# A change to a kernel

A Trainium2 kernel in raw Bass. Each change is traced through the code before it is run; then its result is given, and at the end why.

## The inputs

From the reference program:

~~~python
D_MODEL = 1024
BATCH = 1
SEQ = 128
DEPTH = 2
DEC_BATCH = 1
DEC_SEQ = 512
PAST_LEN = 128
GRID_W = 64
N_AB_LAYERS = (DEPTH + 1) // 2
N_CD_LAYERS = DEPTH // 2
MIX_WIDTH = D_MODEL
HEAD_DIM = 64
ROPE_THETA = 10000.0
RMS_EPS = 1e-6
Q_BLOCK = 128
CONV_W = 4
CONV_LEFT = 2
CONV_RIGHT = CONV_W - 1 - CONV_LEFT
LRU_WIDTH = MIX_WIDTH // 2
LRU_BLOCKS = 8
LRU_BW = LRU_WIDTH // LRU_BLOCKS
LRU_C = 8.0
DIFF_HEADS = (MIX_WIDTH // 2) // (2 * HEAD_DIM)
DIFF_QK = DIFF_HEADS * 2 * HEAD_DIM
DIFF_V = DIFF_HEADS * 2 * HEAD_DIM
IN_AB = 2 * LRU_WIDTH + 2 * DIFF_QK + DIFF_V
DELTA_HEADS = 4
DELTA_DK = (MIX_WIDTH // 2) // DELTA_HEADS
DELTA_DV = DELTA_DK
DELTA_WIDTH = DELTA_HEADS * DELTA_DV
DELTA_CONV_CH = 2 * DELTA_HEADS * DELTA_DK + DELTA_WIDTH
DELTA_CHUNK = 64
GQA_HEADS = (MIX_WIDTH // 2) // HEAD_DIM
GQA_KV_HEADS = 2
GQA_GROUP = GQA_HEADS // GQA_KV_HEADS
GQA_WIDTH = GQA_HEADS * HEAD_DIM
N_EXPERTS = 16
EC_CAPACITY_FACTOR = 2
EXPERT_FF = D_MODEL // 2
~~~

The reference program's inputs, by name, type and shape:

~~~text
x_prompt: float32 [1, 128, 1024]
x_sample: float32 [1, 512, 1024]
state_lru: float32 [1, 1, 2, 512]
cache_diff_k: float32 [1, 1, 128, 4, 2, 64]
cache_diff_v: float32 [1, 1, 128, 4, 128]
state_delta: float32 [1, 1, 2, 4, 128, 128]
cache_gqa_k: float32 [1, 1, 128, 2, 64]
cache_gqa_v: float32 [1, 1, 128, 2, 64]
c: float32 [1, 1024]
c_ctx: float32 [1024]
norm1_g: float32 [2, 1024]
norm2_g: float32 [2, 1024]
w_mod: float32 [2, 1024, 6144]
b_mod: float32 [2, 6144]
w_in_ab: float32 [1, 1024, 2560]
lru_conv_w: float32 [1, 4, 512]
lru_conv_b: float32 [1, 512]
lru_wa: float32 [1, 2, 8, 64, 64]
lru_ba: float32 [1, 2, 512]
lru_wi: float32 [1, 2, 8, 64, 64]
lru_bi: float32 [1, 2, 512]
lru_lam: float32 [1, 2, 512]
diff_q_gain: float32 [1, 64]
diff_k_gain: float32 [1, 64]
diff_lam: float32 [1, 4, 64]
diff_sub_gain: float32 [1, 128]
w_in_cd: float32 [1, 1024, 2832]
delta_conv_w: float32 [1, 4, 1536]
delta_a_log: float32 [1, 2, 4]
delta_dt_bias: float32 [1, 2, 4]
delta_norm_g: float32 [1, 128]
gqa_q_gain: float32 [1, 64]
gqa_k_gain: float32 [1, 64]
w_out: float32 [2, 1024, 1024]
router_w: float32 [2, 1024, 16]
exp_w1: float32 [2, 16, 1024, 512]
exp_w3: float32 [2, 16, 1024, 512]
exp_w2: float32 [2, 16, 512, 1024]
~~~

## The kernel

This version passes the check below. Parts that the changes do not touch are left out, as marked.

~~~python
from contextlib import ExitStack
import concourse.bass as bass
from concourse import mybir
F32 = mybir.dt.float32
U32 = mybir.dt.uint32
ACT = mybir.ActivationFunctionType
ALU = mybir.AluOpType
AX_X = mybir.AxisListType.X
P = 128
D = 1024
KD = D // P
NS, NP = 512, 128
T = NS + NP
NT = T // P
ST = NS // P
HD = 64
PADW = NS + NP + 6
PS0, PP0 = 2, NS + 5
UW = PADW - 3
UP0 = NS + 3
NE, CAPS, CAPP = 16, 64, 16
CAP = CAPS + CAPP
FF = 512
FT = FF // P
# ... lines 25 to 28 left out
WHOLE = ("ident", "ones", "cum0", "cum1", "block")
BLOCKS = ["ident", "neg0", "neg1"] + [f"level{e}{s}" for e in range(2) for s in range(6)]
# ... lines 31 to 33 left out
        self.of = {}
        self.next = 0
    def add(self, name, pair=None):
# ... lines 37 to 40 left out
        self.of[name] = (pair, self.uses[pair])
# ... lines 42 to 49 left out
def build(nc, io, outs):
    with ExitStack() as ctx:
# ... lines 52 to 54 left out
        def S(name):
            if name not in sems:
                sems[name] = ctx.enter_context(nc.semaphore("s_" + name))
            return sems[name]
        PSUM = ctx.enter_context(nc.psum_tensor("pairs", [P, 4, 1024], F32))
# ... lines 60 to 80 left out
        strips = sb("strips", [P, NE])
        sm = sb("sm", [P, 640])
        AR = 23480
        arena = sb("arena", [P, AR])
        C = {n: cst[:, i, :] for i, n in enumerate(WHOLE)}
        C64 = {n: cst64[:, i, :] for i, n in enumerate(BLOCKS)}
        ident, ones = C["ident"], C["ones"]
        def ar(off, *shape):
            n = 1
            for x in shape:
                n *= x
            assert off + n <= AR, (off, n)
            v = arena[:, off:off + n]
            if len(shape) == 2:
                v = v.rearrange("p (a b) -> p a b", b=shape[1])
            elif len(shape) == 3:
                v = v.rearrange("p (a b c) -> p a b c", b=shape[1], c=shape[2])
            return v
# ... lines 99 to 106 left out
        hs = sm[:, 0:8]
        nlam = sm[:, 8:9]
        hba, hbi = sm[:, 16:24], sm[:, 24:32]
        spt = sm[:, 32:112]
        stl = sm[:, 112:120]
        smx = sm[:, 120:160]
# ... lines 113 to 116 left out
        ssq = sm[:, 160:200]
        sps = sm[:, 200:208]
        anl = sm[:, 208:216]
# ... lines 120 to 130 left out
        def filled(eng, name):
            pair, n = units.of[name]
            eng.wait_ge(pair_full[pair], n)
            return PSUM[:, pair, :]
        def release(ins, name):
            ins.then_inc(pair_free[units.of[name][0]], 1)
        def emptied(eng, name):
            pair, n = units.of[name]
            eng.wait_ge(pair_free[pair], n)
# ... lines 140 to 175 left out
        for l in range(2):
# ... lines 177 to 183 left out
            for s in range(6):
                slot_uses[s] += NE // 2
# ... lines 186 to 222 left out
        def setup_late_dma(act):
# ... lines 224 to 237 left out
            for l in range(2):
                act.dma_start(wr[:, l, :, 0:NE], io["router_w"][l].rearrange("(k p) e -> p k e", p=P)).then_inc(q, 16)
        wg = ar(10000, 16, P).rearrange("p (q c) m -> p q c m", c=4)
        def setup_gates_dma(act):
            q = S("late_here")
            for r in range(2):
                for i, w in enumerate(("lru_wa", "lru_wi")):
                    for half in range(2):
                        src = io[w][0, r].rearrange("(t h) c d -> h c t d", h=2)[half]
                        act.dma_start(wg[64 * half:64 * half + 64, 2 * r + i, :, 64 * half:64 * half + 64],
                                      src).then_inc(q, 16)
        LATE_ALL = 16 * (19 + 8)
        def setup_pe(pe):
            pe.wait_ge(S("cols_here"), 16 * 3)
            ps = take(pe, "cols")
            pe.transpose(ps[:, 0:P], ar(6000, 128), ident)
            finish(pe.transpose(ps[:, 512:628], ar(6200, 128)[0:116, :], ident[0:116, 0:116]), "cols")
# ... lines 255 to 257 left out
        def keep_busy(pe, ps, n):
            for _ in range(n):
                pe.matmul(ps[:, 0:512], ident, cst[:, 0:4, :].rearrange("p a b -> p (a b)"), start=True, stop=True)
        def flip_in_pe(pe, tag):
            for k in range(KD):
                ps = take(pe, (tag, k))
                for t in range(NT):
                    last = pe.transpose(ps[:, t * P:t * P + P], rows[:, t, k * P:k * P + P], ident)
                finish(last, (tag, k))
        def mark(v):
            return v.memset(smx[:, 36:37], 0.0)
        def copy(eng, dst, src):
            return eng.activation(dst, src, ACT.Copy) if eng is nc.scalar else eng.tensor_copy(dst, src)
        def flip_in_read(eng, tag, part):
            for k in range(part, KD, 2):
                release(copy(eng, xT[:, k, :], filled(eng, (tag, k))[:, 0:T]), (tag, k))
# ... lines 274 to 288 left out
        negl = sm[:, 216:224]
# ... lines 290 to 303 left out
        def setup_dve(v, step):
# ... lines 305 to 310 left out
            release(v.tensor_copy(cA[:, :], ps[:, 0:P]), "cols")
            v.tensor_reduce(strips[:, :], ident.rearrange("p (q r) -> p r q", r=32)[:, 0:NE, :], AX_X, ALU.add)
            flip_in_read(v, "x_in", 1)
        def setup_late_dve(v, step):
# ... lines 315 to 327 left out
            step(v.tensor_tensor(sps[:, 4:5], sps[:, 3:4], sps[:, 2:3], ALU.subtract))
# ... lines 329 to 332 left out
        def setup_pool(g):
            g.wait_ge(S("zeroed"), 1)
            filled(g, ("mod_rows", 3))
            for half, tiles in enumerate((slice(0, 2), slice(2, NT))):
# ... lines 337 to 340 left out
        modsum = sm[:, 616:624]
# ... lines 342 to 356 left out
        def mod_turn_pe(pe, i, pair=None):
# ... lines 358 to 360 left out
            for f in range(4):
                last = pe.transpose(ps[:, f * P:f * P + P], mrow[i % 2][:, f * P:f * P + P], ident)
            finish(last, u)
        def mod_act(act, i):
# ... lines 365 to 367 left out
            release(copy(act, mrow[i % 2], filled(act, u)[:, 0:512]), u)
# ... lines 369 to 380 left out
        def late_mod_turn(pe, i, row):
# ... lines 382 to 384 left out
            for f in range(4):
                last = pe.transpose(ps[:, f * P:f * P + P], row[:, f * P:f * P + P], ident)
# ... lines 387 to 392 left out
        def late_mod_dve(v, step, i):
            u = ("late_turn", i)
            mod_sums(v, step, i, b_filled(v, u))
            b_release(mark(v), u)
        def mod_sums(v, step, i, ps):
            _, l, m, h = all_mods[i]
            c0 = 8 * m + 4 * h
# ... lines 400 to 402 left out
            b = cA[:, 32 + 48 * l + c0:32 + 48 * l + c0 + 4].unsqueeze(2).broadcast_to((P, 4, 2))
            step(v.tensor_tensor(modt[:, l, c0:c0 + 4, :], sums, b, ALU.add))
# ... lines 405 to 410 left out
        def mod_keep_act(act, i):
            u = ("mod", i)
            ps = filled(act, u)[:, 0:512].rearrange("p (f q r) -> p f q r", q=4, r=32)[:, :, :, 0:2]
            release(act.activation(mod_raw(i), ps, ACT.Copy), u)
        def mod_kept_dve(v, step, i):
            _, l, m, h = all_mods[i]
            emptied(v, ("mod", i))
            c0 = 8 * m + 4 * h
            sums = modsum.rearrange("p (f g) -> p f g", g=2)
            step(v.tensor_reduce(sums, mod_raw(i).rearrange("p f q r -> p f r q"), AX_X, ALU.add))
            b = cA[:, 32 + 48 * l + c0:32 + 48 * l + c0 + 4].unsqueeze(2).broadcast_to((P, 4, 2))
            step(v.tensor_tensor(modt[:, l, c0:c0 + 4, :], sums, b, ALU.add))
# ... lines 423 to 427 left out
        def mod_dve(v, step, i):
            _, l, m, h = all_mods[i]
            u = ("mod", i)
            c0 = 8 * m + 4 * h
# ... lines 432 to 436 left out
            b = cA[:, 32 + 48 * l + c0:32 + 48 * l + c0 + 4].unsqueeze(2).broadcast_to((P, 4, 2))
            if i == 0:
                emptied(v, "cols")
            release(v.tensor_tensor(modt[:, l, c0:c0 + 4, :], sums, b, ALU.add), u)
# ... lines 441 to 453 left out
        seg = ((0, NS), (NS, T))
# ... lines 455 to 467 left out
        root5 = sm[:, 9:14]
        diag5 = ar(20000, T)
        def norm_spread_pe(pe, l, n):
# ... lines 471 to 473 left out
            pe.matmul(ps[:, 0:NS], ones, diag5[:, 0:NS], start=True, stop=True)
            finish(pe.matmul(ps[:, NS:T], ones, diag5[:, NS:T], start=True, stop=True), u)
        def norm_spread_act(act, l, n):
            u = ("nrb", l, n)
            release(copy(act, rstd, filled(act, u)[:, 0:T]), u)
# ... lines 479 to 501 left out
        def norm_root_act(act, l, n):
            ps = filled(act, ("nrm", l, n))
            release(act.activation(root5, ps[:, 0:NT], ACT.Sqrt, scale=1.0 / D, bias=1e-6), ("nrm", l, n))
            if (l, n) == (0, 1):
                mod_act(act, 14)
        def norm_shift_act(act, l, n):
            for k in H_ACT:
                normed(act, l, n, k)
                for g in range(2):
                    a, b = seg[g]
# ... lines 512 to 520 left out
        def norm_rstd_dve(v, step, l, n):
            emptied(v, ("nrm", l, n))
            step(v.reciprocal(root5, root5))
            v.tensor_tensor(diag5.rearrange("p (t c) -> p t c", c=P), ident.unsqueeze(1).broadcast_to((P, NT, P)),
                            root5.unsqueeze(2).broadcast_to((P, NT, P)), ALU.mult).then_inc(S("n_diag"), 1)
        def norm_scale_dve(v, l, n):
            def shifted(k):
                normed(v, l, n, k)
                for g in range(2):
                    a, b = seg[g]
# ... lines 531 to 543 left out
        def proj_T_one(pe, l, c, f):
# ... lines 545 to 549 left out
            if l == 0 and c == 0 and f == 0:
                for k in range(KD):
                    h_here(pe, l, 0, k)
                    pe.matmul(ps[:, 0:NS], lhs(k), hT[:, k, 0:NS], start=(k == 0), stop=(k == KD - 1))
                    last = pe.matmul(ps[:, NS:T], lhs(k), hT[:, k, NS:T], start=(k == 0), stop=(k == KD - 1))
                finish(last, u)
                return
            mmk(pe, ps[:, 0:NS], lhs, lambda k: hT[:, k, 0:NS])
            finish(mmk(pe, ps[:, NS:T], lhs, lambda k: hT[:, k, NS:T]), u)
# ... lines 559 to 583 left out
        def read_T_one(eng, l, c, dst, f, padded):
            u = ("pT", l, c, f)
            ps = filled(eng, u)
            if padded:
                copy(eng, dst[:, f, PS0:PS0 + NS], ps[:, 0:NS]).then_inc(S("pad_evac" + str(f % 2)), 1)
                release(copy(eng, dst[:, f, PP0:PP0 + NP], ps[:, NS:T]), u)
            else:
                release(copy(eng, dst[:, f, :], ps[:, 0:T]), u)
# ... lines 592 to 595 left out
        def read_R_one(eng, l, c, dst, tp):
# ... lines 597 to 600 left out
            release(copy(eng, dst[:, 2 * tp:2 * tp + m, :], ps.rearrange("p (a b) -> p a b", a=2)[:, 0:m, 0:n]), u)
# ... lines 602 to 609 left out
        def pads_dve(v, step, pad):
            step(v.memset(pad[:, :, 0:2], 0.0))
            step(v.memset(pad[:, :, PS0 + NS:PP0], 0.0))
            step(v.memset(pad[:, :, PADW - 1:PADW], 0.0))
        def conv_dve(v, step, out, src, w, b):
            if b is None:
                step(v.tensor_scalar(out, src[:, 0:UW], w(0), None, ALU.mult))
            else:
                step(v.tensor_scalar(out, src[:, 0:UW], w(0), b, ALU.mult, ALU.add))
            for tap in range(1, 4):
                ins = v.scalar_tensor_tensor(out=out, in0=src[:, tap:tap + UW], scalar=w(tap), in1=out,
# ... lines 621 to 624 left out
        def gates_pe(pe, i):
# ... lines 626 to 629 left out
            for q in (2 * (i % 2), 2 * (i % 2) + 1):
                u = ("gate", ct, q)
                ps = take(pe, u)
                pe.matmul(ps[:, 0:NS], wg[:, q, ct, :], uT[:, ct, 0:NS], start=True, stop=True)
                finish(pe.matmul(ps[:, NS:UW], wg[:, q, ct, :], uT[:, ct, NS:UW], start=True, stop=True), u)
        def lru_gates_act(act, step, i):
# ... lines 636 to 642 left out
            release(act.activation(tr, filled(act, ("gate", ct, 2 * d))[:, 0:UW], ACT.Tanh, scale=0.5,
                                   bias=hba[:, c8:c8 + 1]), ("gate", ct, 2 * d))
            release(act.activation(ti, filled(act, ("gate", ct, 2 * d + 1))[:, 0:UW], ACT.Tanh, scale=0.5,
# ... lines 646 to 796 left out
        def lru_scan_dve(v, step, j):
# ... lines 798 to 803 left out
            r = slice(None, None, 1 if d == 0 else -1)
            step(v.tensor_tensor_scan(h[:, 0:NS][:, r], a[:, 0:NS][:, r], ti[:, 0:NS][:, r],
# ... lines 806 to 811 left out
            if d == 1:
                step(v.tensor_tensor(uT[:, ct, 0:NS], hfb[0][:, 0:NS], hfb[1][:, 0:NS], ALU.add))
                step(v.tensor_tensor(uT[:, ct, NS:T], hfb[0][:, UP0:UW], hfb[1][:, UP0:UW], ALU.add))
        pscr = ar(19728, NT * 8, HD)
        oscr = ar(19728, 512)
        def rope_dve(v, step, x, nh, scr):
# ... lines 818 to 821 left out
            for t in range(ST):
# ... lines 823 to 828 left out
                v.tensor_tensor(x1[:, t], a, b, ALU.subtract)
# ... lines 830 to 840 left out
        def hn_act(act, src, scr, eps_scale, ss):
            hn_count[0] += 1
            k = hn_count[0]
            act.activation(scr, src, ACT.Square).then_inc(S("hn_sq"), 1)
# ... lines 845 to 864 left out
        def o_apply(v, step, x, rs, gain, gate_rows=None):
            x4 = x.rearrange("p (h d) -> p h d", d=P)
            step(v.tensor_tensor(x4, x4, rs.unsqueeze(2).broadcast_to((P, 4, P)), ALU.mult))
            ins = v.tensor_tensor(x4, x4, gain.unsqueeze(1).broadcast_to((P, 4, P)), ALU.mult)
            if gate_rows is not None:
                step(ins)
                ins = v.tensor_tensor(x, x, gate_rows, ALU.mult)
# ... lines 872 to 879 left out
        def diff_act(act, step):
            act.wait_ge(S("y_first"), 4)
            for h in range(4):
                release(copy(act, kT[:, h, :], filled(act, ("kT", h))[:, 0:768]), ("kT", h))
            def exps(i, c):
# ... lines 885 to 889 left out
                release(act.activation(pb[i % 2][:, c, 0:n], filled(act, u)[:, 0:n], ACT.Exp,
                                       bias=nmax(i, c), accum_out=psum_of(i, c)), u)
            def dy_read(t):
                u = ("dyT", t)
                release(copy(act, hT[:, 4:8, t * P:t * P + P],
                             filled(act, u)[:, 0:512].rearrange("p (h c) -> p h c", c=P)), u)
            def turned(i):
# ... lines 897 to 900 left out
                release(copy(act, aT[i % 2][:, 0:n], filled(act, u)[:, 0:n]), u)
            for i in range(len(ITS) + 4):
                if i < len(ITS):
                    exps(i, 0)
                if 0 <= i - 2 < len(ITS):
                    turned(i - 2)
# ... lines 907 to 924 left out
        def diff_rows_dve(v, step, j):
# ... lines 926 to 930 left out
            mark(v).then_inc(S(("dq_done", "cache_k_ready")[j]), 1)
            rope_dve(v, step, x[:, 0:ST], 8, ar(2584, 2048))
            if j:
                mark(v).then_inc(S("qk_rows"), 1)
        def diff_dve(v, step):
# ... lines 936 to 938 left out
            for h in range(4):
                release(v.tensor_copy(qT[:, h, :], filled(v, ("qT", h))[:, 0:T]), ("qT", h))
# ... lines 941 to 955 left out
            def rows_out(i):
                t, h = ITS[i]
                release(v.tensor_scalar(osb[:, t, h * P:h * P + P], filled(v, ("do", i))[:, 0:P], rsum(i), None,
# ... lines 959 to 981 left out
        def diff_pe(pe):
# ... lines 983 to 986 left out
            for h in range(4):
                u = ("kT", h)
                ps = take(pe, u)
                c = slice(h * P, h * P + P)
                pe.transpose(ps[:, 0:P], dk_c[:, c], ident)
                for t in range(NT):
                    last = pe.transpose(ps[:, (t + 1) * P:(t + 2) * P], kr[:, t, c], ident)
# ... lines 994 to 996 left out
                for t in range(NT):
                    last = pe.transpose(ps[:, t * P:t * P + P], qr[:, t, c], ident)
# ... lines 999 to 1025 left out
            def dy_turn(t):
# ... lines 1027 to 1029 left out
                for h in range(4):
                    last = pe.transpose(ps[:, h * P:h * P + P], osb[:, t, h * P:h * P + P], ident)
                finish(last, u)
            def turn(i):
# ... lines 1034 to 1036 left out
                for j in range(NT if ITS[i][0] < ST else 1):
                    last = pe.transpose(ps[:, j * P:j * P + P], pb[i % 2][:, 0, j * P:j * P + P], ident)
# ... lines 1039 to 1041 left out
            for i in range(len(ITS) + 3):
                if i < len(ITS):
                    scores(i, 0)
                if 0 <= i - 2 < len(ITS):
                    turn(i - 2)
                if i < 2:
                    keep_busy(pe, PSUM[:, 2, :], 3 if i == 0 else 2)
                if i < len(ITS):
                    scores(i, 1)
                if 0 <= i - 3 < len(ITS):
                    rows(i - 3)
            keep_busy(pe, bank_of(7), 3)
            for t in range(NT):
                dy_turn(t)
        def layer0_outputs(g):
            g.wait_ge(S("cache_k_ready"), 1)
            g.dma_start(outs["new_cache_diff_k"].rearrange("a b t h c d -> t (a b h c d)"), kr[:, ST, :])\
                .then_inc(S("caches"), 16)
            for tp in range(3):
                emptied(g, ("pR", 0, 4, tp))
            g.dma_start(outs["new_cache_diff_v"].rearrange("a b t h d -> t (a b h d)"), vr[:, ST, :])\
                .then_inc(S("caches"), 16)
            g.wait_ge(S("y_first"), 4)
            with nc.allow_non_contiguous_dma(reason="a small state"):
                g.dma_start(outs["new_state_lru"][0, 0].rearrange("r (c p) -> p (r c)", p=P), stl)\
                    .then_inc(S("caches"), 16)
        def out_pe(pe, l):
            if l == 0:
                pe.wait_ge(S("y_here"), 4)
                for t in range(NT):
                    emptied(pe, ("dyT", t))
            else:
                layer1_ready(pe)
            for c in range(2):
                w = arrived(pe, ("out", l, c, 0))
                for f in range(4):
                    u = ("out", l, 4 * c + f)
                    ps = take(pe, u)
                    lhs = lambda k: w[:, k, f * P:f * P + P]
                    mmk(pe, ps[:, 0:NS], lhs, lambda k: hT[:, k, 0:NS])
                    finish(mmk(pe, ps[:, NS:T], lhs, lambda k: hT[:, k, NS:T]), u)
                chunk_last["out", l, c, 0] = u
        def add_gated(v, l, m, k, ps, u):
            a, b = seg[0]
            v.scalar_tensor_tensor(out=xT[:, k, a:b], in0=ps[:, a:b], scalar=modt[:, l, 8 * m + k, 0:1],
                                   in1=xT[:, k, a:b], op0=ALU.mult, op1=ALU.add).then_inc(S("x_half"), 1)
            a, b = seg[1]
            release(v.scalar_tensor_tensor(out=xT[:, k, a:b], in0=ps[:, a:b], scalar=modt[:, l, 8 * m + k, 1:2],
                                           in1=xT[:, k, a:b], op0=ALU.mult, op1=ALU.add), u)
        def residual_dve(v, step, l, kind):
            nl, nn = (l, 1) if kind == "out" else (l + 1, 0)
            for k in range(KD):
                u = (kind, l, k)
                add_gated(v, l, 2 if kind == "out" else 5, k, filled(v, u), u)
                if k >= 2 and kind == "out":
                    norm_add(v, nl, nn, k - 1)
# ... lines 1098 to 1109 stand in the diff
        hrow = ar(12800, NT, D)
        rows_m = ar(12800, NT, D)
        xrow = ar(12800, NT, D)
        grow = ar(17920, D)
        def route_pe(pe, l):
            u = ("logit", l)
            ps = take(pe, u)
            if l == 0:
                mod_rows_pe(pe, 15)
            else:
                keep_busy(pe, ps, 2)
            for k in range(KD):
                h_here(pe, l, 1, k)
                out = ps[32 * (k % 4):32 * (k % 4) + 32, :]
                pe.matmul(out[:, 0:NS], wr[:, l, k, :], hT[:, k, 0:NS], start=(k < 4), stop=(k >= 4))
                last = pe.matmul(out[:, NS:T], wr[:, l, k, :], hT[:, k, NS:T], start=(k < 4), stop=(k >= 4))
            finish(last, u)
            for t in range(NT):
                u = ("hr", l, t)
                ps = take(pe, u)
                for k in range(KD):
                    last = pe.transpose(ps[:, k * P:k * P + P], hT[:, k, t * P:t * P + P], ident)
                finish(last, u)
                if t == 0:
                    emptied(pe, ("logit", l))
                    u = ("lrow", l)
                    ps = take(pe, u)
                    for j in range(NT):
                        last = pe.matmul(ps[:, NE * j:NE * j + NE], logits4[:, j * P:j * P + P], strips[:, :],
                                         start=True, stop=True)
                    finish(last, u)
            if l == 0:
                mod_turn_pe(pe, 14)
                mod_turn_pe(pe, 15)
                mod_rows_pe(pe, 16)
            pe.wait_ge(S("aff"), l + 1)
# ... lines 1146 to 1152 stand in the diff
                    u = ("xr", t)
                    ps = take(pe, u)
                    for k in range(KD):
                        last = pe.transpose(ps[:, k * P:k * P + P], xT[:, k, t * P:t * P + P], ident)
                    finish(last, u)
            if l == 1:
                pe.wait_ge(S("x_half"), 24)
                for k in range(4, KD):
                    emptied(pe, ("out", 1, k))
                residual_rows((0, 1, 2))
            if l == 0:
                for i in range(17, 20):
                    mod_rows_pe(pe, i)
                    mod_turn_pe(pe, i - 1)
                mod_turn_pe(pe, 19)
# ... lines 1168 to 1177 stand in the diff
        def beside_first_pe(pe, l):
            if l == 0:
                return
            for g in range(2):
                u = ("grow", g)
                ps = take(pe, u, 1 + g)
                for k in range(KD):
                    col = modt[:, 1, 40 + k, g:g + 1].broadcast_to((P, P))
                    last = pe.matmul(ps[:, k * P:k * P + P], col, ident, start=True, stop=True)
                finish(last, u)
        def beside_first_act(act, l):
            if l == 0:
                return
            for g in range(2):
                u = ("grow", g)
                r = (slice(0, CAPS), slice(CAPS, CAP))[g]
                release(copy(act, grow[r], filled(act, u)[r]), u)
        def route_act(act, step, l):
            if l == 0:
                mod_act(act, 15)
            act.activation(sps[:, 6:7], sps[:, 0:1], ACT.Exp)
            for t in range(NT):
                u = ("hr", l, t)
                release(copy(act, hrow[:, t, :], filled(act, u)), u)
                if t == 0:
                    act.wait_ge(S("lg_sub"), l + 1)
                    act.activation(lg, lg, ACT.Exp).then_inc(S("lg_exp"), 1)
            if l == 0:
                mod_keep_act(act, 14)
                mod_keep_act(act, 15)
                for i in range(16, 20):
                    mod_act(act, i)
                    if i > 16:
                        mod_keep_act(act, i - 1)
                mod_keep_act(act, 19)
            if l == 1:
                act.wait_ge(S("h_stored"), 32)
                for t in range(NT):
                    u = ("xr", t)
                    release(copy(act, xrow[:, t, :], filled(act, u)), u)
# ... lines 1218 to 1251 stand in the diff
            g.dma_start(DR["h", l].rearrange("(t p) d -> p t d", p=P), hrow).then_inc(S("h_stored"), 16)
        xe = [hflat[0:CAP, 1024 * i:1024 * i + 1024] for i in range(2)]
        ye = [hflat[0:CAP, 2048 + 1024 * i:3072 + 1024 * i] for i in range(2)]
        xeT = [ar(20000 + 640 * i, 2, 4 * CAP) for i in range(2)]
        hid = [ar(21280 + 320 * i, FT, CAP) for i in range(2)]
        slu = [hflat[:, 4096 + 320 * i:4416 + 320 * i].rearrange("p (f t) -> p f t", f=FT) for i in range(2)]
        PER = (1, 1, 2, 1)
        lin = [PSUM[:, 1, 0:FT * CAP].rearrange("p (f t) -> p f t", f=FT),
               PSUM[:, 2, :].rearrange("p (h b) -> p h b", h=2)[:, :, 0:2 * CAP].rearrange("p h (f t) -> p h f t", f=2)]
        lin_of = lambda j, f: lin[1][:, f // 2, f % 2, :] if j else lin[0][:, f, :]
        def moe_pe(pe, l):
            while units.next % 4:
                u = ("skip", l, units.next)
                take(pe, u)
                units.uses[units.of[u][0]] -= 1
            base = list(units.uses)
            moe_base[l] = base
            def take_at(pair, i, n):
                pe.wait_ge(pair_free[pair], i * PER[pair] + (base[pair] + n))
            def gather_T(i, par):
                pe.wait_ge(S(f"gathered{par}"), (i - par) * 8 + (16 + 128 * l))
                take_at(0, i, 0)
                ps = PSUM[:, 0, :]
                for k in range(KD):
                    o = 512 * (k // 4) + CAP * (k % 4)
                    last = pe.transpose(ps[:, o:o + CAP], xe[par][:, k::KD], ident[0:CAP, 0:CAP])
                last.then_inc(pair_full[0], 1)
            def expert(i, par, nxt):
                s = 3 - 3 * par
                w1, w3 = (slots[s + j].rearrange("p (k n) -> p k n", n=FF) for j in range(2))
                w2 = slots[s + 2].rearrange("p (k n) -> p k n", n=D)
                pe.wait_ge(pair_free[0], i + (base[0] + 1))
                for j, w in enumerate((w1, w3)):
                    pe.wait_ge(w_here[s + j], (i - par) * 8 + 16 * (slot_of["exp", l, s + j] + 1))
                    take_at(1 + j, i, 0)
                    for f in range(FT):
                        for k in range(KD):
                            rhs = xeT[par][:, k // 4, CAP * (k % 4):CAP * (k % 4) + CAP]
                            for c in range(0, P, 64):
                                last = pe.matmul(lin_of(j, f)[c:c + 64, :], w[:, k, f * P + c:f * P + c + 64], rhs,
                                                 start=(k == 0), stop=(k == KD - 1))
                        if f == FT - 1 or (j, f) == (1, 1):
                            last.then_inc(pair_full[1 + j], 1)
                if nxt is not None:
                    gather_T(nxt, 1 - par)
                pe.wait_ge(w_here[s + 2], (i - par) * 8 + 16 * (slot_of["exp", l, s + 2] + 1))
                take_at(3, i, 0)
                for f0, f1 in ((0, 2), (2, FT)):
                    pe.wait_ge(pair_free[2], i * 2 + (base[2] + f1 // 2))
                    for half in range(2):
                        for f in range(f0, f1):
                            last = pe.matmul(PSUM[0:CAP, 3, 512 * half:512 * half + 512], hid[par][:, f, :],
                                             w2[:, f, 512 * half:512 * half + 512], start=(f == 0), stop=(f == FT - 1))
                last.then_inc(pair_full[3], 1)
            take_at(0, 0, 0)
# ... lines 1307 to 1310 left out
            with pe.Fori(0, NE // 2 - 1) as i:
                expert(i * 2, 0, i * 2 + 1)
                expert(i * 2 + 1, 1, i * 2 + 2)
            expert(NE - 2, 0, NE - 1)
            expert(NE - 1, 1, None)
            for pair in range(4):
                units.uses[pair] = base[pair] + NE * PER[pair]
        def moe_act_run(act, l):
            base = moe_base[l]
            def xt(i, par):
                act.wait_ge(pair_full[0], i + (base[0] + 1))
                ps = PSUM[:, 0, :].rearrange("p (a b) -> p a b", a=2)[:, :, 0:4 * CAP]
                act.activation(xeT[par], ps, ACT.Copy).then_inc(pair_free[0], 1)
            def expert(i, par, nxt):
                act.wait_ge(pair_full[1], i + (base[1] + 1))
                act.activation(slu[par], lin[0], ACT.Silu).then_inc(pair_free[1], 1)
                if nxt is not None:
                    xt(nxt, 1 - par)
                if l == 1:
                    return
                act.wait_ge(pair_full[3], i + (base[3] + 1))
                act.wait_ge(S(f"y_room{par}"), (i - par) * 8 + 16)
                act.activation(ye[par][:, 0:512], PSUM[0:CAP, 3, 0:512], ACT.Copy, scale=gateT[:, bass.ds(i, 1)])\
                    .then_inc(S("y_low"), 1)
            emptied(act, ("gi", l))
            xt(0, 0)
            beside_first_act(act, l)
            with act.Fori(0, NE // 2 - 1) as i:
                expert(i * 2, 0, i * 2 + 1)
                expert(i * 2 + 1, 1, i * 2 + 2)
            expert(NE - 2, 0, NE - 1)
            expert(NE - 1, 1, None)
        def moe_dve(v, step, l):
            base = moe_base[l]
            def expert(i, par):
                v.wait_ge(pair_free[1], i + (base[1] + 1))
                for h in range(2):
                    f = slice(2 * h, 2 * h + 2)
                    v.wait_ge(pair_full[2], i * 2 + (base[2] + h + 1))
                    v.tensor_tensor(hid[par][:, f, :], slu[par][:, f, :], lin[1][:, h], ALU.mult)\
                        .then_inc(pair_free[2], 1)
                v.wait_ge(pair_full[3], i + (base[3] + 1))
                if l == 1:
                    v.wait_ge(S(f"out_room{par}"), (i - par) * 16 + 16)
                    v.scalar_tensor_tensor(out=ye[par], in0=PSUM[0:CAP, 3, :], scalar=gateT[:, bass.ds(i, 1)],
                                           in1=grow[0:CAP], op0=ALU.mult, op1=ALU.mult).then_inc(pair_free[3], 1)
                    return
                v.wait_ge(S("y_low"), i + 1)
                v.tensor_scalar(ye[par][:, 512:1024], PSUM[0:CAP, 3, 512:1024], gateT[:, bass.ds(i, 1)], None,
                                ALU.mult).then_inc(pair_free[3], 1)
            emptied(v, ("gi", l))
            if l == 0:
                for i in range(14, 20):
                    mod_kept_dve(v, step, i)
            if l == 1:
                for g in range(2):
                    emptied(v, ("grow", g))
            with v.Fori(0, NE // 2) as i:
                expert(i * 2, 0)
# ... lines 1370 to 1376 stand in the diff
                if e >= 2:
                    g.wait_ge(pair_full[0], base[0] + e - 1)
                g.indirect_dma_start(xe[e % 2], None, DR["h", l], off(e)).then_inc(S(f"gathered{e % 2}"), 16)
            for e in range(3):
                gather(e)
            if l == 1:
                for t in range(NT):
                    emptied(g, ("xr", t))
                g.dma_start(outs["y_sample"][0].rearrange("(t p) d -> p t d", p=P), xrow[:, 0:ST, :])\
                    .then_inc(S("out_room0"), 16)
                g.dma_start(outs["y_prompt"][0], xrow[:, ST, :]).then_inc(S("out_room1"), 16)
            for e in range(NE):
                if e + 3 < NE:
                    gather(e + 3)
                g.wait_ge(pair_free[3], base[3] + e + 1)
                if l == 1:
                    if e:
                        g.wait_ge(S(f"out_room{(e - 1) % 2}"), 32 * ((e - 1) // 2 + 1) + 16)
                    else:
                        g.wait_ge(S("out_room0"), 16)
                        g.wait_ge(S("out_room1"), 16)
                    room = S(f"out_room{e % 2}")
                    g.indirect_dma_start(outs["y_sample"][0], bass.IndirectOffsetOnAxis(ap=idxT[0:CAPS, e:e + 1], axis=0),
                                         ye[e % 2][0:CAPS], None, compute_op=ALU.add).then_inc(room, 16)
                    g.indirect_dma_start(outs["y_prompt"][0],
                                         bass.IndirectOffsetOnAxis(ap=idx_p[:, e:e + 1], axis=0),
                                         ye[e % 2][CAPS:CAP], None, compute_op=ALU.add).then_inc(room, 16)
                    continue
                if e:
                    g.wait_ge(S(f"y_room{(e - 1) % 2}"), 16 * ((e - 1) // 2 + 1) + 16)
                g.indirect_dma_start(DR["m"], off(e), ye[e % 2], None, compute_op=ALU.add)\
                    .then_inc(S(f"y_room{e % 2}"), 16)
        def read_by_now(sp, c):
            u = chunk_last[c]
            (b_filled if u[0] == "late" else filled)(sp, u)
        def load_stream(sp):
            for c, s, prev in loads:
                if c[0] != "experts":
                    if prev is not None:
                        if prev[0] == "experts":
                            l = prev[1]
                            sp.wait_ge(pair_full[1 + s], moe_base[l][1 + s] + NE * PER[1 + s])
                        else:
                            read_by_now(sp, prev)
                    if c == chunks[0][1]:
                        sp.wait_ge(S("x_here"), 16 * NT)
                    if c == chunks[1][1]:
                        sp.wait_ge(S("m_quarter3"), 16)
                    src, n = chunk_src(c)
                    sp.dma_start(chunk(c), src.rearrange("(k p) n -> p k n", p=P)).then_inc(w_here[s], 16)
                    if c == ins[0][0]:
                        setup_late_dma(sp)
                        sp.wait_ge(S("zeroed"), 2)
                        setup_gates_dma(sp)
                    if c == wouts[c[1]][1]:
                        filled(sp, ("dyT", ST) if c[1] == 0 else ("cyT", 3))
# ... lines 1433 to 1437 left out
        def load_expert(sp, l, i, par, j, wait):
# ... lines 1439 to 1444 left out
            if j == 2:
                dst, src = slots[s].rearrange("p (k n) -> p k n", n=D), w[:, bass.ds(i * FT, FT), :]
            else:
                dst, src = slots[s].unsqueeze(1), w[:, bass.ds(i, 1), :]
            sp.dma_start(dst, src).then_inc(w_here[s], 16)
        def experts_stream(sp, l, prev):
# ... lines 1451 to 1454 left out
            with sp.Fori(1, NE // 2) as i:
# ... lines 1456 to 1458 left out
        def gather_sum_act(act, l):
            for par in range(2):
                act.wait_ge(S(f"y_room{par}"), 16 + 128)
            for pair in range(4):
                act.wait_ge(pair_free[pair], moe_base[l][pair] + NE * PER[pair])
# ... lines 1464 to 1470 left out
        def sum_pe(pe, l):
# ... lines 1472 to 1474 left out
            for k in range(KD + 3):
                if k < KD:
# ... lines 1477 to 1480 left out
                    for t in range(NT):
                        last = pe.transpose(ps[:, t * P:t * P + P], rows_m[:, t, k * P:k * P + P], ident)
# ... lines 1483 to 1490 left out
        def outputs_sp(sp, n_out):
            for par in range(2):
                sp.wait_ge(S(f"out_room{par}"), 16 + 32 * NE // 2)
# ... lines 1494 to 1530 left out
        beta = sm[:, 256:296]
        gdec = sm[:, 296:336]
        gsm = sm[:, 336:496]
        eG = sm[:, 496:536]
        eGL = sm[:, 536:576]
        bG = sm[:, 576:616]
        alog_dtb = sm[:, 624:640]
# ... lines 1538 to 1554 left out
        def gqa_act(act, step):
            for g in range(4):
                release(copy(act, gqT[:, g, :], filled(act, ("gqT", g))[:, 0:T]), ("gqT", g))
            def exps(j, e):
# ... lines 1559 to 1567 left out
                release(act.activation(gp[j % 2][:, e, 0:n], filled(act, u)[:, 0:n], ACT.Exp, bias=nmax(j, e),
                                       accum_out=psum_of(j, e)), u)
            def turned(j):
# ... lines 1571 to 1574 left out
                release(copy(act, gaT[j % 2][:, 0:n], filled(act, u)[:, 256:256 + n]), u)
            for i in range(len(GP) + 2):
                if 0 <= i - 2 < len(GP):
                    turned(i - 2)
# ... lines 1579 to 1581 left out
        def decay_dve(v, step):
# ... lines 1583 to 1586 left out
            for x in range(2):
                for c, r in enumerate((slice(0, CK), slice(CK, P))):
# ... lines 1589 to 1596 left out
            for c, r in enumerate((slice(0, CK), slice(CK, P))):
# ... lines 1598 to 1611 left out
        def gqa_rows_dve(v, step, j):
            rs = ar(20888, 2048)
            if j == 1:
                hn_dve(v, step, 3, zq, gscr, ssq, 8, HD, gqg)
                mark(v).then_inc(S("gq_done"), 1)
# ... lines 1617 to 1619 left out
            mark(v).then_inc(S("cache_k_ready"), 1)
# ... lines 1621 to 1626 left out
            mark(v).then_inc(S("qk_rows"), 1)
        def gqa_dve(v, step):
            for n in range(2):
                release(v.tensor_copy(gkT[:, n, :], filled(v, ("gkT", n))[:, 0:768]), ("gkT", n))
# ... lines 1631 to 1670 left out
        def gqa_pe(pe):
            pe.wait_ge(S("qk_rows"), 2)
            pe.wait_ge(S("gqa_cache"), 32)
            for g in range(4):
                u = ("gqT", g)
                ps = take(pe, u)
                for t in range(NT):
                    last = pe.transpose(ps[:, t * P:t * P + P], z2[:, t, 16 + g * P:16 + g * P + P], ident)
                finish(last, u)
            for n in range(2):
                u = ("gkT", n)
                ps = take(pe, u)
                pe.transpose(ps[:, 0:P], cdup[:, n * P:n * P + P], ident)
                for t in range(NT):
                    last = pe.transpose(ps[:, (t + 1) * P:(t + 2) * P], kdup[:, t, n * P:n * P + P], ident)
# ... lines 1686 to 1692 left out
            def scores(j, e):
# ... lines 1694 to 1696 left out
                r = slice(64 * e, 64 * e + 64)
# ... lines 1698 to 1703 left out
            def turn(j, e):
# ... lines 1705 to 1708 left out
                for b in range(nk):
# ... lines 1710 to 1713 left out
                    ins = pe.transpose(out, gp[j % 2][:, e, b * P:b * P + P], ident)
# ... lines 1715 to 1753 left out
        HALF = [slice(0, CK), slice(CK, P)]
# ... lines 1755 to 1774 left out
        x64 = lambda j: heads64(xxt(j)[:, 0:256])
# ... lines 1776 to 1797 left out
        def conv_pe(pe):
            for ct in range(12):
# ... lines 1800 to 1803 left out
                for m in range(NT):
                    out = ps[:, m * P:m * P + P]
                    if m < ST:
                        for h, r in enumerate(HALF):
                            o = P * (m if h == 0 else 3 - m) + CK * h
                            last = pe.matmul(out[r], c[:, o:o + CK], ident, start=True, stop=True)
                    else:
                        last = pe.transpose(out, c[:, UP0:UP0 + P], ident)
                finish(last, u)
        def conv_read(eng, ct):
# ... lines 1814 to 1817 left out
            release(copy(eng, dst, filled(eng, u)[:, 0:T].rearrange("p (t c) -> p t c", c=P)), u)
        def read_gate(eng, part):
            for tp in range(3):
                if (tp + 3) % 2 == part:
                    u = ("pR", 1, 3, tp)
                    ps = filled(eng, u)
                    if tp == 2:
                        release(copy(eng, gate[:, ST, :], ps[:, 0:512]), u)
# ... lines 1826 to 1832 left out
                    release(ins, u)
        def heads4(x):
            return x.rearrange("p t (h d) -> p t h d", d=P)
        def dec_sums(pe, ps, j):
            pe.matmul(heads64(ps[:, 0:256]), C["block"], a64(j), start=True, stop=False)
            return pe.matmul(heads64(ps[:, 0:256]), ident, scal(neg_g, j, CK), start=False, stop=True)
# ... lines 1839 to 1852 left out
        def delta_pe(pe):
# ... lines 1854 to 1856 left out
            def kq(m):
                pe.wait_ge(S("dn_rows"), 1 if m in (0, 3) else 2)
                for u, x, b in ((("kT", m), dk, 1), (("qT", m), dq, 3)):
                    ps = b_take(pe, u, b)
                    for h in range(4):
                        last = pe.transpose(ps[:, h * P:h * P + P], x[:, m, h * P:h * P + P], ident)
# ... lines 1863 to 1878 left out
            def qd(j):
# ... lines 1880 to 1882 left out
                for h in range(4):
                    last = pe.transpose(ps[:, h * P:h * P + P], qe(j)[:, h, :], ident)
                b_finish(last, u)
            def am(j):
# ... lines 1887 to 1891 left out
                for h in range(4):
                    for r, other in (HALF, HALF[::-1]):
                        pe.matmul(ps[other, CK * h:CK * h + CK], C64["ident"][r, :], am64(j)[r, h, :],
                                  start=True, stop=True)
                        last = pe.matmul(pt[r, CK * h:CK * h + CK], am64(j)[r, h, :], C64["ident"][r, :],
# ... lines 1897 to 2033 left out
            for b in range(4):
                u = ("cyT", b)
                ps = take(pe, u)
                for m in range(NT):
# ... lines 2038 to 2041 left out
                    last = pe.transpose(out, oacc[:, m, b * P:b * P + P], swap if m in (2, 3) else ident)
# ... lines 2043 to 2055 left out
        def delta_act(act, step):
# ... lines 2057 to 2139 left out
            for b in range(4):
                release(copy(act, hT[:, b, :], filled(act, ("cyT", b))[:, 0:T]), ("cyT", b))
        def diag(v, j):
            v.tensor_tensor(a64(j), over_heads(C64["ident"]), scal(gsm, j, CK), ALU.mult).then_inc(S("dl_diag"), 1)
        def dec_read(v, step, j):
            e, u = j % 2, ("dec", j)
            ps = heads64((filled if j < 2 else b_filled)(v, u)[:, 0:256])
            step(v.tensor_tensor(a64(j), over_heads(C64[f"neg{e}"]), ps, ALU.subtract))
            (release if j < 2 else b_release)(v.tensor_tensor(qk64(j), ps, over_heads(C64[f"neg{1 - e}"]), ALU.add), u)
        def decay_sums_dve(v, step):
            mark(v).then_inc(S("dl_g"), 1)
            ps = filled(v, "G")
            step(v.tensor_copy(gsm[:, 0:120], ps[:, 0:120]))
            release(v.tensor_copy(gsm[:, 120:160], ps[:, 592:632]), "G")
            emptied(v, "G")
            v.tensor_tensor(eGL, gsm[:, 40:80], gsm[:, 0:40], ALU.subtract).then_inc(S("dl_gsm"), 1)
# ... lines 2156 to 2162 left out
        def delta_dve(v, step):
            for ct in range(8):
                conv_read(v, ct)
            for c in range(2):
                step(v.tensor_copy(swap[:, CK * c:CK * c + CK], ident[:, CK - CK * c:P - CK * c]))
# ... lines 2168 to 2175 left out
            def unit_rows(tiles):
# ... lines 2177 to 2181 left out
                mark(v).then_inc(S("dn_rows"), 1)
# ... lines 2183 to 2195 left out
            def x_first(j):
# ... lines 2197 to 2201 left out
                one = C64["ident"].unsqueeze(1).unsqueeze(1).broadcast_to((P, 2, 4, CK))
                b_release(v.tensor_tensor(x, one, two_of64(j % 2), ALU.subtract), ut)
                b_emptied(v, ut)
            def x_next(j, s):
                ut = ("xT", j, s)
                b_filled(v, ut)
                if s < 5:
                    x = xxt(j).rearrange("p (k x) -> p k x", k=2)
                    b_release(v.tensor_tensor(x, x, two_of(j % 2), ALU.subtract), ut)
                else:
                    x = xxt(j)[:, 256:512]
                    b_release(v.tensor_tensor(x, x, two_of(j % 2)[:, 1, :], ALU.subtract), ut)
                b_emptied(v, ut)
            def values_new(j):
# ... lines 2216 to 2219 left out
                b_release(v.tensor_tensor(u_all(j), u_all(j), ps, ALU.subtract), u)
# ... lines 2221 to 2502 left out
def layout(inputs):
# ... lines 2504 to 2512 left out
    t = np.arange(NS)
# ... lines 2514 to 2517 left out
    same = i // CK == j // CK
# ... lines 2519 to 2524 left out
def program(nc, arrays):
    io = {k: nc.dram_tensor("in_" + k, v.shape, F32, kind="ExternalInput").ap() for k, v in arrays.items()}
# ... lines 2527 to 2536 left out
~~~

## The check

Each version is built for the chip and then run in the instruction-level simulator with its race detector on. The run must end, and the outputs must be finite and agree with the reference within bounds. A version can fail by a data race, a semaphore race, a deadlock, NaN or inf, wrong values, a read of memory that it has not written, or a refusal by the build. The simulator fills memory that was never written with NaN and refuses most reads of bytes that still belong to an earlier tile.

## Change 1, to the kernel above

~~~diff
--- before.py
+++ after.py
@@ -1098,12 +1098,16 @@
             if kind == "out":
                 norm_add(v, nl, nn, KD - 1)
             v.wait_ge(S("x_half"), 8 * (2 * l + (1 if kind == "out" else 2)))
-        lg = ar(18700, NT, NE)
+        lgp = ar(18620, NT, 32)
+        lg = lgp[:, :, 0:NE]
         logits4 = ar(18800, T)
-        affT = logits4[0:NE, :]
-        g16 = ar(19500, CAP)[0:NE, :]
-        i16 = ar(19600, CAP)[0:NE, :].bitcast(U32)
-        i16f = ar(19700, CAP)[0:NE, :]
+        aff = logits4[0:96, 0:256]
+        best, best_i, best_f = ar(19500, CAPS)[0:96, :], ar(19600, CAPS)[0:96, :].bitcast(U32), ar(19700, CAPS)[0:96, :]
+        turned, turned_f = (ar(20008 + CAPS * i, CAPS)[0:96, :] for i in range(2))
+        half_ge, half_d = ar(19300, NE)[0:CAPS, :], ar(19316, NE)[0:CAPS, :]
+        best_c = ar(20140, CAPS)[0:96, :]
+        low_half = ar(19332, 32)
+        first_of = sm[0:96, 224:225]
         gateT = ar(19968, NE)[0:CAP, :]
         idxT = ar(19984, NE)[0:CAP, :].bitcast(U32)
         idx_p = ar(19900, NE)[0:CAPP, :].bitcast(U32)
@@ -1146,7 +1150,8 @@
             u = ("affT", l)
             ps = take(pe, u)
             for t in range(NT):
-                last = pe.transpose(ps[0:NE, t * P:t * P + P], lg[:, t, :], ident)
+                q, c = t // 2, P * (t % 2)
+                last = pe.matmul(ps[32 * q:32 * q + 32, c:c + P], lgp[:, t, :], ident, start=True, stop=True)
             finish(last, u)
             def residual_rows(tiles):
                 for t in tiles:
@@ -1168,10 +1173,15 @@
             pe.wait_ge(S("top"), l + 1)
             u = ("gi", l)
             ps = take(pe, u)
-            pe.transpose(ps[0:CAP, 0:16], g16, ident[0:NE, 0:NE])
-            last = pe.transpose(ps[0:CAP, 16:32], i16f, ident[0:NE, 0:NE])
+            pick = lambda out, src, r: pe.matmul(out, src, ident[r:r + 32, r:r + NE], start=True, stop=True)
+            pick(ps[0:CAPS, 16:32], best_f[0:32], 0)
+            pick(ps[0:CAPS, 48:64], turned_f[32:64], 32)
+            pick(ps[CAPS:96, 16:32], best_f[64:96, 0:32], 64)
             if l == 1:
-                last = pe.transpose(ps[0:CAPP, 32:48], i16f[:, CAPS:CAP], ident[0:NE, 0:NE])
+                pick(ps[0:32, 64:80], best_f[64:96, 0:32], 64)
+            pick(ps[0:CAPS, 0:16], best[0:32], 0)
+            pick(ps[0:CAPS, 32:48], turned[32:64], 32)
+            last = pick(ps[CAPS:96, 0:16], best[64:96, 0:32], 64)
             finish(last, u)
             if l == 1:
                 residual_rows((3, 4))
@@ -1218,34 +1228,49 @@
         def route_dve(v, step, l):
             u = ("logit", l)
             release(v.tensor_copy(logits4, filled(v, u)[:, 0:T]), u)
+            v.memset(lgp[:, :, NE:32], 0.0)
+            if l == 0:
+                for q in range(3):
+                    v.memset(first_of[32 * q:32 * q + 32], 256.0 * q)
             u = ("lrow", l)
             ps = filled(v, u)[:, 0:80].rearrange("p (t e) -> p t e", e=NE)
             step(v.tensor_reduce(smx[:, 0:5], ps, AX_X, ALU.max))
             release(v.tensor_tensor(lg, ps, smx[:, 0:5].unsqueeze(2).broadcast_to((P, NT, NE)), ALU.subtract), u)
             emptied(v, u)
             mark(v).then_inc(S("lg_sub"), 1)
+            v.memset(aff[64:96, P:256], -1.0)
             v.wait_ge(S("lg_exp"), l + 1)
             step(v.tensor_reduce(smx[:, 5:10], lg, AX_X, ALU.add))
             step(v.reciprocal(smx[:, 5:10], smx[:, 5:10]))
             v.tensor_tensor(lg, lg, smx[:, 5:10].unsqueeze(2).broadcast_to((P, NT, NE)), ALU.mult)\
                 .then_inc(S("aff"), 1)
             u = ("affT", l)
-            release(v.tensor_copy(affT, filled(v, u)[0:NE, 0:T]), u)
+            ps = filled(v, u)
+            step(v.tensor_copy(aff[0:64], ps[0:64, 0:256]))
+            release(v.tensor_copy(aff[64:96, 0:P], ps[64:96, 0:P]), u)
             emptied(v, u)
-            for (a, b), c0, rounds in ((seg[0], 0, CAPS // 8), (seg[1], CAPS, CAPP // 8)):
-                for r in range(rounds):
-                    c = slice(c0 + 8 * r, c0 + 8 * r + 8)
-                    step(v.max(g16[:, c], affT[:, a:b]))
-                    step(v.max_index(i16[:, c], g16[:, c], affT[:, a:b]))
-                    step(v.match_replace(affT[:, a:b], g16[:, c], affT[:, a:b], -1.0))
-            step(v.tensor_copy(i16f, i16))
-            v.tensor_scalar(i16f[:, CAPS:CAP], i16f[:, CAPS:CAP], float(NS), None, ALU.add).then_inc(S("top"), 1)
+            for r in range(CAPS // 8):
+                c = slice(8 * r, 8 * r + 8)
+                step(v.max(best[:, c], aff))
+                step(v.max_index(best_i[:, c], best[:, c], aff))
+                step(v.match_replace(aff, best[:, c], aff, -1.0))
+            v.tensor_copy(turned[32:64], best[32:64, ::-1])
+            step(v.tensor_copy(best_c, best_i))
+            v.tensor_scalar(turned_f[32:64], best_c[32:64, ::-1], first_of[32:64], None, ALU.add)
+            step(v.tensor_scalar(best_f, best_c, first_of, None, ALU.add))
+            mark(v).then_inc(S("top"), 1)
             u = ("gi", l)
             ps = filled(v, u)
-            step(v.tensor_copy(gateT, ps[0:CAP, 0:16]))
+            step(v.tensor_copy(low_half[0:CAPS], ps[0:CAPS, 0:32]))
+            v.tensor_tensor(half_ge, low_half[0:CAPS, 0:16], ps[0:CAPS, 32:48], ALU.is_ge)
+            step(v.tensor_tensor(half_d, low_half[0:CAPS, 16:32], ps[0:CAPS, 48:64], ALU.subtract))
+            step(v.tensor_tensor(half_d, half_d, half_ge, ALU.mult))
+            step(v.tensor_tensor(idxT[0:CAPS], half_d, ps[0:CAPS, 48:64], ALU.add))
+            v.tensor_copy(idxT[CAPS:CAP], ps[CAPS:CAP, 16:32]).then_inc(S("picked"), 1)
             if l == 1:
-                step(v.tensor_scalar(idx_p, ps[0:CAPP, 32:48], float(-NS), None, ALU.add))
-            release(v.tensor_copy(idxT, ps[0:CAP, 16:32]), u)
+                step(v.tensor_scalar(idx_p, ps[0:CAPP, 64:80], float(-NS), None, ALU.add))
+            step(v.tensor_tensor(gateT[0:CAPS], low_half[0:CAPS, 0:16], ps[0:CAPS, 32:48], ALU.max))
+            release(v.tensor_copy(gateT[CAPS:CAP], ps[CAPS:CAP, 0:16]), u)
         def route_pool(g, l):
             for t in range(NT):
                 emptied(g, ("hr", l, t))
@@ -1370,7 +1395,7 @@
                 expert(i * 2 + 1, 1)
         def moe_pool(g, l):
             base = moe_base[l]
-            emptied(g, ("gi", l))
+            g.wait_ge(S("picked"), l + 1)
             g.wait_ge(S("h_stored"), 16 * (l + 1))
             off = lambda e: bass.IndirectOffsetOnAxis(ap=idxT[:, e:e + 1], axis=0)
             def gather(e):
~~~

### Trace

1. The hunks, in order.
- Scratch: `lgp` is arena 18620..18780 with 32 columns per tile, and `lg` is its first 16. `aff` is `logits4[0:96, 0:256]`, 18800..19056. `best`, `best_i`, `best_f` sit at 19500, 19600, 19700, each 64 wide. `turned` and `turned_f` cover 20008..20136 and `best_c` 20140..20204. `half_ge`, `half_d`, `low_half` cover 19300..19364. `first_of` is `sm` column 224.
- `route_pe`, unit `affT`: five transposes become five matmuls into three 32-row strips.
- `route_pe`, unit `gi`: six picks, seven for l=1, with 32-row operands.
- `route_dve`: padding, eight rounds of top-8 on 96 rows, a merge of two halves, and an increment of `picked`.
- `moe_pool`: the wait on `gi` becomes a wait on `picked`.

2. Is `affT` laid out as the search expects? t=0: q=0, c=0. t=1: q=0, c=128. t=2: q=1, c=0. t=3: q=1, c=128. t=4: q=2, c=0. Rows 0..15 hold sample tokens 0..255, rows 32..47 tokens 256..511, rows 64..79 the prompt in columns 0..127. Each matmul has K=128 and M=32, output at partition 0, 32 or 64, all in one bank. t=1 with `start=True` clears the bits of quadrant 0, but the Trainium skill's PSUM page says only bits are cleared, not data, and nothing accumulates. The result of t=0 stays.

3. Are all bytes read in `affT` written? `v.memset(lgp[:, :, NE:32], 0.0)` fills the padding; `lg` is filled by the subtract, Exp and multiply. PE waits `S("aff")`, incremented by a DVE instruction that follows stepped ones after the memset. Padding rows are finite zeros. DVE copies `ps[0:64, 0:256]` and `ps[64:96, 0:P]`, both written; `aff[64:96, P:256]` is set to -1. All 96 by 256 elements exist.

4. Could that -1 memset, or the later copies, overwrite `logits4` while PE reads it for `lrow`? DVE first passes `filled(v, u)` for `lrow`, which PE signals on its last such matmul. That closes it.

5. Eight rounds, r=0..7, fill columns 0..63. The prompt strip has 128 real values, so 64 picks never reach the -1 columns; the same holds for zero padding rows. Each max, index and replace is stepped. The first max follows `emptied(v, u)`, after the last copy's release. Values are finite and the indices lie below 256.

6. Does the merge select the top 64 of 512? `turned[c]` is the second half's value 63-c. Of two descending lists, the elementwise max of A[c] and B[63-c] is exactly the top 64 set. `half_ge` selects, and `half_d*half_ge + idxB` gives A's index when it is 1 and B's otherwise. Slot order changes, but gather, gate and scatter all use the same column and slot, so order does not matter. `first_of` is 0, 256, 512: global indices for the strips, and 512 equals NS for the prompt.

7. Transposing picks: out[c, e] = src[r+e, c] through `ident[r:r+32, r:r+NE]`. The sources are 32 full rows, all finite, so no NaN times zero arises. `ps[0:64]` gets columns 0..63 and `ps[64:96]` gets prompt columns 0..31, of which 64..79 are used. For l=1, `ps[0:32, 64:80]` holds prompt indices plus 512, and `idx_p` subtracts NS. K partitions and identity rows start alike at 0, 32 or 64.

8. Do the picks collide? The first uses row tile 0, the second row tile 32, both writing `ps[0:64]` in one bank with no wait between. The Trainium skill's PSUM page says different row tiles writing one bank × quadrant at once raise `PSUM_COLLISION` on silicon. Nothing separates these writes but queue order. The columns are disjoint, and PE matmuls start and complete in order. The check is a simulator with a race detector; no printed line shows whether it models concurrent row tiles, so this stays open as the main hardware risk. No byte is written twice.

9. DVE hazards in the merge. `half_ge` is not stepped, but the following `half_d` instruction is, so its wait precedes the multiply. `turned_f` is followed by the stepped `best_f`, then `mark` increments `top`. `turned` is followed by the stepped `best_c`. Each `tensor_tensor` that reads `ps` has one PSUM input (`ps`) and one SBUF input (`low_half` or `half_d`), which satisfies the one-PSUM-tensor rule. The two-SBUF multiply starts both operands at partition 0. The operands at 32 and 64 span 32 rows or fewer.

10. Pool after the wait change. `picked` is incremented by the copy of `idxT[CAPS:CAP]`, after the stepped write of `idxT[0:CAPS]`. So all 80 rows are there before the first gather. `gateT` and `idx_p` come later. Is `idx_p` then read too early? The scatter first waits `pair_free[3] >= base[3] + e + 1`, which DVE increments in its expert, after the stepped `idx_p`. `gateT` is read by ACT after `emptied(act, ("gi", l))` and by DVE after its own `emptied(v, ("gi", l))`.

11. Does the earlier gather overwrite anything live? The definition of `hflat` is left out. The stores and row reads are still ordered by `h_stored` and, in `route_pool`, by `emptied(g, ("hr", l, t))`. The remaining work up to the `gi` release reads `ps` and `low_half`, neither of them among the printed gather targets. `picked` has one increment per layer against waits of 1 and 2, so no rival increment can meet it.

12. Scratch overlaps. `xeT[0]` at 20000..20640 overlays `turned` and `best_c`; ACT writes it after `gi` is emptied, when PE and DVE reads are done. `diag5` overlays them too, but its PE reads ended before the logits. `grow`, 17920..18944, overlays `lgp` and `aff`, and ACT writes it after `gi`. The half buffers lie in `logits4` columns 500..564, last read for `lrow`. Does `mod_raw` or `mrow` use 18620..18700, or anything use `sm` column 224? Those definitions are left out; the printed `sm` names stop at 224 and resume at 256.

13. Weighing. Data, indices, synchronization and operands close. Still open are the row tiles sharing a bank in `gi` (possible B, if the simulator models it) and the unseen owners of 18620..18700. The riskiest new access for a pass is the gather of `idxT` under `picked`, closed by the stepped `idxT[0:CAPS]` write and the increment on the last copy. The forecast is a pass, with moderate confidence.

Verdict before the run: it passes the check (chance of passing: 64 in 100).

### Result

The version failed with a data race.

~~~text
PsumBankConflict: PSUM bank conflict (core 0): PE WRITE(pairs) and the earlier PE WRITE(pairs) both use PSUM bank 4, partitions 0-31, and nothing orders them: the earlier instruction is PE instruction #1086 and engine PE is only synchronized with PE instructions through #1077. PSUM collision: two Tensor Engine matmuls from different row tiles (stationary operands at SBUF partitions 0 and 32, tiling mode 32x64) write the same PSUM bank quadrant (partitions 0-63 and 0-63) without ordering. The PE array runs different row tiles of one tiling mode concurrently; on trn2 this is NRT error 1004 (PSUM_COLLISION) at 4 or more fp32 columns per matmul and silently wrong sums at 1-2 columns.
Prior Instruction I-1478 :  PE Matmult wait:S[s_pair_free2]>=48 out=[dt.float32@pairs_set+2064:[[4096, 64], [1, 16]]] in=[dt.float32@cst_set:[[640, 32], [1, 16]], dt.float32@arena_set+19700:[[23480, 32], [1, 64]]] start_tensor_calc=True stop_tensor_calc=True tile_size=(32, 64) tile_position=(0, 0) 
Current Instruction I-1479 :  PE Matmult out=[dt.float32@pairs_set+2096:[[4096, 64], [1, 16]]] in=[dt.float32@cst_set+20512:[[640, 32], [1, 16]], dt.float32@arena_set+771432:[[23480, 32], [1, 64]]] start_tensor_calc=True stop_tensor_calc=True tile_size=(32, 64) tile_position=(32, 0) 
~~~

## Trying a fix

Step 8 found this: the first two picks, `best_f[0:32]` and `turned_f[32:64]`, are the message's row tiles 0 and 32, unordered in bank 4. The l=1 pick from row 64 collides likewise. One 96-row contraction removes the row tiles, but needs all 96 rows of `turned` and `turned_f`.

~~~diff
--- before.py
+++ after.py
@@ -1174,13 +1174,13 @@
             u = ("gi", l)
             ps = take(pe, u)
-            pick = lambda out, src, r: pe.matmul(out, src, ident[r:r + 32, r:r + NE], start=True, stop=True)
-            pick(ps[0:CAPS, 16:32], best_f[0:32], 0)
-            pick(ps[0:CAPS, 48:64], turned_f[32:64], 32)
-            pick(ps[CAPS:96, 16:32], best_f[64:96, 0:32], 64)
+            pick = lambda out, src, r: pe.matmul(out, src, ident[0:96, r:r + NE], start=True, stop=True)
+            pick(ps[0:CAPS, 16:32], best_f, 0)
+            pick(ps[0:CAPS, 48:64], turned_f, 32)
+            pick(ps[CAPS:96, 16:32], best_f[:, 0:32], 64)
             if l == 1:
-                pick(ps[0:32, 64:80], best_f[64:96, 0:32], 64)
-            pick(ps[0:CAPS, 0:16], best[0:32], 0)
-            pick(ps[0:CAPS, 32:48], turned[32:64], 32)
-            last = pick(ps[CAPS:96, 0:16], best[64:96, 0:32], 64)
+                pick(ps[0:32, 64:80], best_f[:, 0:32], 64)
+            pick(ps[0:CAPS, 0:16], best, 0)
+            pick(ps[0:CAPS, 32:48], turned, 32)
+            last = pick(ps[CAPS:96, 0:16], best[:, 0:32], 64)
             finish(last, u)
             if l == 1:
@@ -1255,7 +1255,7 @@
                 step(v.max_index(best_i[:, c], best[:, c], aff))
                 step(v.match_replace(aff, best[:, c], aff, -1.0))
-            v.tensor_copy(turned[32:64], best[32:64, ::-1])
+            v.tensor_copy(turned, best[:, ::-1])
             step(v.tensor_copy(best_c, best_i))
-            v.tensor_scalar(turned_f[32:64], best_c[32:64, ::-1], first_of[32:64], None, ALU.add)
+            v.tensor_scalar(turned_f, best_c[:, ::-1], first_of, None, ALU.add)
             step(v.tensor_scalar(best_f, best_c, first_of, None, ALU.add))
             mark(v).then_inc(S("top"), 1)
~~~

Every pick now contracts partitions 0..95, so none occupies a different row tile; the shifted identity columns still select rows 0, 32 or 64. The added terms are finite values times zero, because both reversed tiles are now filled on 96 rows. Those rows lie in columns the layer already reused under the same waits. The remaining risk is a later fault that the stop hid, such as the unseen owners of 18620..18700, so a pass is likely but not sure. Chance of passing: 77 in 100.

The patched version passed the check.

The run confirms that the wider contraction removes the reported overlap, and the check finds no further fault; the patched version was not run on a chip. The try's sentence that the l=1 pick from row 64 collides likewise is not shown: the message speaks of row tiles of one tiling mode and names two picks of tile size 32x64, while that pick has only 32 output rows. The later picks `best[0:32]` and `turned[32:64]` do have the shape of the reported pair. That the added rows of `turned` and `turned_f` are free rests on this pass, since other uses of the arena may stand in left-out lines. The patch cures the fault without an added wait. It gives up only the 32-row operands of the picks: `turned` and `turned_f` now hold 96 rows, and in each pick 80 of the 96 contracted rows meet only zeros of the identity. The merge and the early `picked` stay.

## Why change 1 failed

The deciding rule stands in the message and in the Trainium skill's PSUM page: different row tiles of one tiling mode may not write one bank × quadrant at the same time, and software must synchronise them. Before the change, the `gi` transposes all read 16 rows from partition 0, so they shared one row tile.

A chip can meet this fault: the skill page gives error 1004 at four or more fp32 columns, and each pick writes 16.

The trace in hindsight. Step 8 found the exact pair and the rule, then left it open: "no printed line shows whether it models concurrent row tiles". It also leaned on "PE matmuls start and complete in order", although the PSUM page's warning is about concurrent row tiles, and its measured case is two TensorE writes in one tiling mode.

The check's text names a race detector and lists a data race among the causes of failure. Two unordered writes that the page calls a collision are such a race, so step 8 should have counted as a likely failure; step 13 then outvoted it with steps that found nothing. Step 13's claim that synchronization closes is false, and the riskiest new access was this pair of picks, not the gather of `idxT`.

Step 7 is right that the operands of each pick start alike at 0, 32 or 64, but that agreement does not keep the row tiles of different picks apart. Step 2's reasoning on `affT` holds: those matmuls contract over all 128 partitions, so they share one row tile.

To carry over. When a change slices matmul operands so that they sit in different row tiles of one tiling mode, check whether matmuls from different row tiles write one PSUM bank and quadrant with no wait between them; queue order and disjoint columns do not protect them.
